# A change to a kernel

A Trainium2 kernel in raw Bass. Each change is traced through the code before it is run; then its result is given, and at the end why.

## The inputs

From the reference program:

~~~python
D_MODEL = 1024
BATCH = 1
SEQ = 256
DEPTH = 2
GRID_W = 64
CTX_LEN = 256
N_MIXERS = 2
N_MOD = 9
D_FF = 2816
GMLP_D_FF = 6 * D_MODEL
GMLP_HALF = GMLP_D_FF // 2
CHUNK = 128
GMLP_GROUPS = 8
HEAD_DIM = 128
N_HEADS = D_MODEL // HEAD_DIM
N_KV_HEADS = 2
Q_DIM = N_HEADS * HEAD_DIM
KV_DIM = N_KV_HEADS * HEAD_DIM
ROPE_THETA = 10000.0
Q_BLOCK = 128
LN_EPS = 1e-5
RMS_EPS = 1e-6
ALPHA = (2.0 * DEPTH) ** 0.25
BETA = (8.0 * DEPTH) ** -0.25
N_A = (DEPTH + 1) // 2
N_B = DEPTH // 2
EPS = 1e-6
NEG_INF = -1e30
HEAD_DIM_2 = 64
ATT_HEADS = 8
ATT_WIDTH = ATT_HEADS * HEAD_DIM_2
MOBA_BLOCK = 256
MOBA_TOPK = 3
MOBA_Q_CHUNK = 32
CONV_WIDTH = 256
CONV_GROUPS = 4
CONV_KERNEL = 31
GLA_HEADS = 4
GLA_DK = 64
GLA_DV = 64
GLA_KWIDTH = GLA_HEADS * GLA_DK
GLA_VWIDTH = GLA_HEADS * GLA_DV
GLA_GATE_RANK = 16
GLA_TAU = 16.0
GLA_CHUNK = 64
MIX_WIDTH = ATT_WIDTH + CONV_WIDTH + GLA_VWIDTH
FFN_RES = 0.5
_drawn_inputs = setup_inputs
def setup_inputs(seed=0):
    out = dict(first_inputs(seed))
    for name, value in second_inputs(seed + 1).items():
        if name != "x":
            out[name + "_2"] = value
    return out
def setup_inputs(seed=0):
    import zlib
    import numpy as np
    out = dict(_drawn_inputs(seed))
    spreads = {}
    factors = {'ctx': 4.063,
     'b_mod': 3.234,
     'gmlp_ln_g': 8.0,
     'gmlp_ln_b': 8.0,
     'gmlp_b_s': 8.0,
     'attn_q_norm': 8.0,
     'attn_k_norm': 8.0,
     'ffn1_norm_2': 5.497,
     'mix_norm_2': 3.299,
     'q_norm_2': 8.0,
     'k_norm_2': 8.0,
     'conv_b_2': 8.0,
     'conv_norm_g_2': 19.009,
     'conv_norm_b_2': 49.742,
     'gla_gate_b_2': 7.935,
     'gla_out_norm_2': 7.383,
     'ffn2_norm_2': 5.323}
    for name, (base, spread) in spreads.items():
        noise = np.random.default_rng([zlib.crc32(name.encode()), seed]).standard_normal(out[name].shape)
        drawn = base * np.exp(spread * noise) if base else spread * noise
        out[name] = __import__('jax').numpy.asarray(drawn.astype(out[name].dtype))
    for name, factor in factors.items():
        out[name] = (out[name] * factor).astype(out[name].dtype)
    return out
~~~

## The kernel

This version passes the check below. Parts that the changes do not touch are left out, as marked.

~~~python
from contextlib import ExitStack
import numpy as np
import concourse.bass as bass
from concourse import mybir
P = 128
B2 = 6
F32 = mybir.dt.float32
F32R = mybir.dt.float32r
I32 = mybir.dt.int32
ALU = mybir.AluOpType
ACT = mybir.ActivationFunctionType
AX = mybir.AxisListType
D = 1024
KD = D // P
T = 256
# ... lines 16 to 23 stand in the diff
GROUPS = {2: (12, 10), 1: (22,)}
GM_HALF = 3072
GM_UNITS = GM_HALF // 256
GM_FIRST = 4
SG_GROUPS = 8
# ... lines 29 to 40 left out
PI_BELOW = 3.1415925
CW = 256
LAST_TAKEN, LAST_LOADED = (0, 1, 3, 5), (0, 2, 4, 5)
ATT_UNITS = (4, 5, 0, 1, 2, 3)
ATT_MODS, ATT_LOADS = (1, 3), (5, 5, 9, 9)
# ... lines 46 to 52 stand in the diff
NEXT_MODS, NEXT_LOADS, NEXT_COLUMNS = (2, 2, 3, 3, 4, 4, 5, 5), (3, 3, 5, 5, 6, 6, 7, 7), (5, 7)
FF_COLUMNS = (10, 18)
NATURAL, MIXED = tuple(range(8)), (0, 1, 4, 5, 6, 7, 2, 3)
MIX_TAPS = (0, 0, 0, 6, 12, 18, 24, 31, 31, 31, 31, 31)
MIX_POOL_TAPS, MIX_DVE_TAPS = (7, 10, 24), (24, 28, 31)
def plan():
    subs = []
    for l in range(DEPTH):
# ... lines 61 to 63 left out
        subs.append(dict(block=1, layer=l, kind="ffn", part=0, streams=both, post=both))
        subs.append(dict(block=1, layer=l, kind=mixer, part=1, streams=both, post=(0,) if last else both))
        subs.append(dict(block=1, layer=l, kind="ffn", part=2, streams=(0,) if last else both,
                         post=(0,) if last else both))
    for l in range(DEPTH):
        for part, kind in enumerate(("ffn", "mix", "ffn")):
            subs.append(dict(block=2, layer=l, kind=kind, part=part, streams=(0,), post=(0,)))
    n = dict(unit=FIRST, inq=FIRST, h=FIRST, sg=0, group=0, half=0, pre=0, tr=0, mix=0, tile=0, hi=0, sqa=0, sqp=0)
    for i, s in enumerate(subs):
# ... lines 73 to 76 left out
        if s["block"] == 2:
            s["m"] = i - B2
# ... lines 79 to 82 left out
        if i <= B2:
            n["tr"] += ns
        if s["kind"] == "ffn" and s["block"] == 2:
            n["unit"] += 33
            n["inq"] += KF
            n["h"] += KF
            n["sg"] += KF
            n["tile"] += 7
        elif s["kind"] == "ffn":
            s["groups"] = GROUPS[ns]
            n["unit"] += KF + KF // 2
            n["inq"] += KF
            n["h"] += KF
            n["sg"] += KF
# ... lines 97 to 120 left out
        self.sem, self.names, self.at = sem, names.split(), 0
# ... lines 122 to 126 left out
        self.at = (self.at + 1) % len(self.names)
# ... lines 128 to 130 left out
    def __init__(self, eng, sem, start=0):
        self.eng, self.sem, self.n, self.loop = eng, sem, start, None
# ... lines 133 to 150 left out
def program(nc, ins, out, subs):
    u_end = subs[-1]["n_unit"] + dict(ffn=33, gmlp=36, attn=10, mix=16)[subs[-1]["kind"]]
    with ExitStack() as ctx:
        def sb(name, shape, dt=F32):
            return ctx.enter_context(nc.sbuf_tensor(name, shape, dt))
        def sem(name):
            return ctx.enter_context(nc.semaphore(name))
        modc = sb("modc", [P, 2, 3, 2, KD])
        prea = sb("prea", [P, 2, KD])
# ... lines 160 to 169 left out
        wh = sb("wh", [P, 2, 2048], F32R)
        wl = sb("wl", [P, 2, 2048], F32R)
# ... lines 172 to 178 left out
        sg = sb("sg", [P, 2, 512])
        ht = sb("ht", [P, 2, 512])
        wst = sb("wst", [P, SG_GROUPS, P])
        def alias(*shapes):
            with ExitStack() as a:
                return [a.enter_context(nc.sbuf_tensor(n, s, d)) for n, s, d in shapes]
        xh, xl = alias(("xh", [P, KD, 2 * T], F32R), ("xl", [P, KD, 2 * T], F32R))
        xh2, xl2, qt_t, kt_t, qeo, sc_t, states = alias(
            ("xh2", [P, KD, XS], F32R), ("xl2", [P, KD, XS], F32R), ("qt_t", [P, 2, T], F32), ("kt_t", [P, 2, T], F32),
            ("qeo", [P, 2, 2, T], F32), ("sc_t", [P, 8, P], F32), ("states", [P, 2, 3, P], F32))
        _, pt0, pt1 = alias(("before_pt0", [P, 2 * KD * XS], F32), ("pt0", [P, 2, 4, T], F32), ("pt1", [P, 2, 4, P], F32))
        p_b, p_c = ht[:].rearrange("p a (h q) -> p (a h) q", h=2), sg[:].rearrange("p a (h q) -> p (a h) q", h=4)
        lnp_flat, wst_flat = lnp[:].rearrange("p a b -> p (a b)"), wst[:].rearrange("p a b -> p (a b)")
        ch_t = lnp_flat[:, 0:576].rearrange("p (a b) -> p a b", a=2)
        cw_t = lnp_flat[:, 576:640].rearrange("p (a b) -> p a b", a=2)
        cacc = lnp_flat[:, 640:1152].rearrange("p (a b) -> p a b", a=2)
        ctok = lnp_flat[:, 1152:1664].rearrange("p (a b) -> p a b", a=2)
        rope_g = wst_flat[:, 0:512].rearrange("p (g n t f) -> p g n t f", g=2, n=4, t=TT)
        cg_t = wst_flat[0:32, 512:768]
# ... lines 198 to 203 stand in the diff
        zt = (zt0, zt1)
        by_one = (gate[:, 1], acc[:, 1])
        zm = (mraw[:, 0, 0], mraw[:, 1, 0])
        first_w, = alias(("first_w", [P, 6, 2, D], F32))
        ptmp, z = alias(("ptmp", [P, 2, KD, T], F32), ("z", [P, TT, D], F32))
        v, = alias(("v", [P, GM_UNITS, 2 * TT, CW], F32))
        gm_h, = alias(("gm_h", [P, 2 * GM_UNITS, 512], F32R))
        by_gm = (sg[:].rearrange("p a b -> p (a b)"), ht[:].rearrange("p a b -> p (a b)"))
# ... lines 212 to 214 left out
        ql, kvc, ptb, qt1, kt1, tm1 = alias(("ql", [P, TT, QKV], F32), ("kvc", [P, TT, 2 * KV_HEADS * HD], F32),
# ... lines 216 to 218 left out
        proj, om, gg, e1, e2, e3, kt, ke, hx = alias(
# ... lines 220 to 222 left out
        _, p_a = alias(("before_p_a", [P, TT * (3072 + D + 256)], F32), ("p_a", [P, 4, T], F32))
# ... lines 224 to 229 left out
        shift_col = sb("shift_col", [P, 2, 2])
# ... lines 231 to 247 left out
        ps = ctx.enter_context(nc.psum_tensor("ps", [P, 8, 512], F32))
        squares, turn_buf = om[:, :, 512:1024], om[:, :, 0:512]
        factor_q, factor_k = (nrm[:, i].rearrange("p (t h) -> p t h", t=TT) for i in range(2))
        tap_slot = [w[:, a, b * P:(b + 1) * P] for w in (sg, ht) for a in range(2) for b in range(4)]
        xT = x[:, 0].rearrange("p t d -> p (t d)").rearrange("p (k q) -> p k q", k=KD)
        sq = lnp_flat.rearrange("p (k q) -> p k q", k=KD)
        rstd_b = rope[:].rearrange("p t a d -> p (t a d)")
# ... lines 255 to 271 left out
        w_used = sem("w_used")
# ... lines 273 to 279 left out
        gate_ps, gate_row, gate_taken = sem("gate_ps"), sem("gate_row"), sem("gate_taken")
        pair_free = sem("pair_free")
        sg_ready, h_ready = sem("sg_ready"), sem("h_ready")
        y_tile = sem("y_tile")
        y_evac, y_half = sem("y_evac"), sem("y_half")
# ... lines 285 to 290 stand in the diff
        tr_first, tr_done = sem("tr_first"), sem("tr_done")
        tr_act, tr_dve = sem("tr_act"), sem("tr_dve")
        x_mod = sem("x_mod")
        pre_hi, pre_ready = sem("pre_hi"), sem("pre_ready")
        var_ready, rstd_ready = sem("var_ready"), sem("rstd_ready")
# ... lines 296 to 357 left out
            if s["block"] == 1:
                return (xh, xl) if two(s) else tuple(w[:, :, ONE_AT:ONE_AT + T] for w in (xh, xl))
            return (xh2, xl2)
        def inner_first(s, i):
            return INNER_AT[s["i"]] + i * (2 * T + INNER_STEP[s["i"]])
# ... lines 363 to 368 stand in the diff
            return [(n // 4, n % 4) for n, at in enumerate(table[s["i"] == 0]) if at == idx]
        def two_columns(s, idx):
            at = TWO_COLUMNS[s["i"] == 0]
            return at.index(idx) if idx in at else None
        def ahead(s, idx, table):
# ... lines 374 to 386 left out
        def sections(s, sec):
            return 2 * s["i"] + max(0, s["i"] - B2) + sec
        def order_in(s):
            return NATURAL if s["i"] == B2 else subs[s["i"] - 1]["order"]
# ... lines 391 to 394 left out
        def after(s):
            return subs[s["i"] + 1] if s["i"] + 1 < len(subs) else None
# ... lines 397 to 412 left out
        def _(sp):
# ... lines 414 to 423 left out
            def load(u, count, halves, by_column=False):
                slot = u % 2
                sp.wait_ge(wlo_done, count)
                for half, a in enumerate(halves):
# ... lines 428 to 433 left out
                    sp.dma_start(dst, a).then_inc(wraw_full[slot], 16)
            def first_phase(s, n, src, nxt, by_column=False):
                for idx in range(n):
# ... lines 437 to 443 left out
                    if idx == TWO_LOADS[False][0] and gm_end[0]:
                        sp.wait_ge(w_used, gm_end[0])
# ... lines 446 to 450 left out
            def phase(n, per, src, mods=None, by_column=False):
                u0 = unit[0]
                def body(idx, j, i):
                    load(u0 + j, idx + u0, src(idx), by_column)
                    if mods is not None:
                        if j == 1 and gm_end[0]:
                            sp.wait_ge(w_used, gm_end[0])
# ... lines 458 to 461 left out
            for full in wraw_full:
                sp.sem_inc(full, 16 * FIRST)
            for full in mraw_full:
                sp.sem_inc(full, 64)
            sp.sem_inc(bias_full, 32)
# ... lines 467 to 565 left out
        def _(pool):
# ... lines 567 to 578 left out
            def split(where, par, width):
                steps.link(pool.tensor_copy(hh[:, where], ht[:, par, 0:width]))
                pool.tensor_tensor(hl[:, where], ht[:, par, 0:width], hh[:, where].bitcast(F32), ALU.subtract)\
                    .then_inc(h_ready, 1)
            def split_h(s, n, q0, h0, width):
                def body(idx, j, i):
                    pool.wait_ge(pair_free, idx + (q0 + 2))
                    split(bass.ds(idx * width, width) if two(s) else inner_at(s, idx, j), (q0 + j) % 2, width)
                loop(pool, n, 2, body, steps, 2)
            def load_ln(at):
                pool.wait_ge(ln_used, at["i"] - 1)
                if at["i"] < 5:
                    pool.wait_ge(mcol_done, sections(subs[5 if at["i"] == 4 else at["i"] + 1], 1) + 1)
# ... lines 592 to 627 left out
            for s in subs:
                nxt = after(s)
                if s["block"] == 2:
                    if s["kind"] == "ffn":
                        for n in range(5, 8):
                            j = order_in(s)[n]
                            pool.wait_ge(xt_ready, 8 * s["m"] + n + 1)
                            pool.tensor_tensor(sq[:, j], xT[:, j], xT[:, j], ALU.mult).then_inc(sq_pool, 1)
# ... lines 636 to 642 left out
                if nxt and nxt["block"] == 2:
                    if nxt["i"] > B2:
                        pool.wait_ge(gain_used, nxt["i"] - B2)
# ... lines 646 to 650 left out
                if s["kind"] == "ffn" and s["block"] == 2:
                    pool.wait_ge(w_used, s["n_unit"])
                    def halves(idx, j, i):
                        pool.wait_ge(hidden, idx + (s["n_sg"] - subs[B2]["n_sg"] + 1))
                        split(inner_at(s, idx, j), j % 2, T)
                    loop(pool, KF, 2, halves, steps, 2)
                elif s["kind"] == "ffn":
# ... lines 658 to 660 left out
                    for g, n in enumerate(s["groups"]):
                        pool.wait_ge(w_used, s["n_unit"] + 18 * g)
# ... lines 663 to 666 left out
                elif s["kind"] == "gmlp":
# ... lines 668 to 673 left out
                    for m in range(2 * GM_UNITS):
                        if m == 2 * GM_FIRST:
                            load_ln(s)
                            pool.wait_ge(w_used, s["n_unit"] + GM_UNITS + 2 * GM_FIRST)
# ... lines 678 to 680 left out
                        pool.tensor_tensor(lo, ht[:, m % 2], hi.bitcast(F32), ALU.subtract).then_inc(h_ready, 1)
# ... lines 682 to 716 left out
        def _(act):
            steps = Steps(act, astep)
            def split_next(u, i=0, each=0):
                slot = (u + 1) % 2
                act.wait_ge(wraw_full[slot], i * (16 * each) + 32 * ((u + 1) // 2 + 1))
                act.wait_ge(w_used, i * each + u)
                act.activation(wh[:, slot], wraw[:, slot], ACT.Copy).then_inc(whi_done, 1)
# ... lines 724 to 735 left out
            act.activation(svec[:], cvec[:], ACT.Silu).then_inc(svec_ready, 1)
            act.sem_inc(whi_done, FIRST)
            act.wait_ge(wraw_full[0], 16 * FIRST + 32)
            act.activation(wh[:, 0], wraw[:, 0], ACT.Copy).then_inc(whi_done, 1)
            now = [xh, xl]
            def prepare_half(s, k, c, source=None):
# ... lines 742 to 745 left out
                for kc in range(4):
                    last = act.activation(ptmp[:, c, kc], ps[:, 4 * c + kc // 2, (kc % 2) * T:(kc % 2 + 1) * T], ACT.Identity,
                                          bias=modc[:, s["i"] % 2, 0, c, kc:kc + 1], scale=prea[:, c, kc:kc + 1])
                last.then_inc(tr_act, 1)
                split_input(r, c)
            def split_input(r, c):
                for half, ready in enumerate((tr_act, tr_dve)):
                    act.wait_ge(ready, r + 1)
                    act.activation(now[0][:, 4 * half:4 * half + 4, c * T:(c + 1) * T], ptmp[:, c, 4 * half:4 * half + 4],
                                   ACT.Copy).then_inc(pre_hi, 1)
            def arrive(s):
                pre, shift = prea[:, 0], modc[:, s["i"] % 2, 0, 0]
                act.wait_ge(x_mod, s["i"] + 1)
                if s["kind"] == "mix":
                    for n, j in enumerate(order_in(s)):
                        act.wait_ge(xt_ready, 8 * s["m"] + n + 1)
                        act.activation(sq[:, j], xT[:, j], ACT.Square).then_inc(sq_act, 1)
                    for n, j in enumerate(order_in(s)):
                        act.wait_ge(t_ready, s["n_mix"] * 8 + n + 1)
                        act.activation(xh2[:, j, 0:T], sq[:, j], ACT.Identity, bias=shift[:, j:j + 1]).then_inc(hi_ready, 1)
                    return
                xf = halves_of(s)[0]
                act.activation(xf[:, :, T:XW], shift.unsqueeze(2).broadcast_to([P, KD, XW - T]), ACT.Copy).then_inc(hi_ready, 1)
                for n, j in enumerate(order_in(s)):
                    act.wait_ge(xt_ready, 8 * s["m"] + n + 1)
                    act.activation(xf[:, j, 0:T], xT[:, j], ACT.Copy, scale=pre[:, j:j + 1]).then_inc(hi_ready, 1)
                    if n < 5:
                        act.activation(sq[:, j], xT[:, j], ACT.Square).then_inc(sq_act, 1)
            for s in subs:
# ... lines 775 to 784 left out
                elif s["i"] == B2:
                    arrive(s)
                if s["kind"] == "ffn" and s["block"] == 2:
                    u0, q0 = s["n_unit"], s["n_inq"]
                    b0 = s["n_sg"] - subs[B2]["n_sg"]
                    split_next(u0)
                    for i in range(32):
                        if u0 + i + 2 < u_end:
                            split_next(u0 + i + 1)
                        if i == 0:
                            act.wait_ge(rb_ps, s["m"] + 1)
# ... lines 796 to 806 stand in the diff
                    for g, n in enumerate(s["groups"]):
                        q0 = s["n_inq"] + m0
                        def evac(idx, j, i):
                            pair = (q0 + j) % 2
                            act.wait_ge(w_used, idx + (u0 + 1))
                            act.wait_ge(pair_free, idx + q0)
                            act.activation(sg[:, pair, 0:W], ps[:, 2 * pair, 0:W], ACT.Silu).then_inc(sg_ready, 1)
# ... lines 814 to 823 left out
                elif s["kind"] == "gmlp":
                    u0, q0 = s["n_unit"], s["n_inq"]
                    def gelu(idx, j, i):
                        pair = (q0 + j) % 2
                        act.wait_ge(w_used, idx + (u0 + 1))
# ... lines 829 to 831 left out
                        op.then_inc(pair_free, 1)
# ... lines 833 to 837 left out
                    for n in (GM_FIRST, GM_UNITS - GM_FIRST):
                        for i in range(first, first + n):
                            split_next(u1)
                            u1 += 1
                            act.wait_ge(w_used, u1)
                            act.wait_ge(pair_free, q1 + i + 1)
                            if i == GM_FIRST:
                                act.wait_ge(by_free, 1)
                            for r in range(2):
                                act.activation(sg[:, r], ps[:, 2 * ((q1 + i) % 2) + r], ACT.Gelu).then_inc(sg_ready, 1)
# ... lines 848 to 851 left out
                elif s["kind"] == "attn":
                    u0, q0 = s["n_unit"], s["n_inq"]
                    def unit(i, split=True):
                        if i and split:
                            split_next(u0 + i)
                        if i < 6:
                            act.wait_ge(w_used, u0 + i + 1)
# ... lines 859 to 864 left out
                            op.then_inc(pair_free, 1)
                            act.wait_ge(pair_free, q0 + i + 2)
# ... lines 867 to 922 left out
                elif s["kind"] == "mix":
# ... lines 924 to 927 left out
                    def unit(i, split=True):
# ... lines 929 to 933 left out
                        if i < 12:
                            act.wait_ge(w_used, u0 + i + 1)
                            at = MIX_UNITS[i] * CW
                            src = ps[:, i % 2].rearrange("p (t c) -> p t c", t=TT)
                            if i == 1:
                                stage("sig", act.activation(hx[:], src, ACT.Sigmoid))
                                act.sem_inc(pair_free, 1)
                            elif i == 11:
                                stage("silu", act.activation(gg[:], src, ACT.Silu))
                                act.sem_inc(pair_free, 1)
                            else:
                                act.activation(proj[:, :, at:at + CW], src, ACT.Copy).then_inc(pair_free, 1)
# ... lines 946 to 960 left out
                    def square(g):
                        act.wait_ge(pair_free, q0 + 3 + 2 * g + 2)
# ... lines 963 to 971 left out
                    def high(name, chunk, banks):
# ... lines 973 to 1045 left out
        def _(dve):
            steps = Steps(dve, vstep)
            steps.link(dve.memset(st[:], 0.0))
            dve.sem_inc(wlo_done, FIRST + 1)
            dve.sem_inc(pair_free, FIRST + 1)
            dve.sem_inc(h_ready, FIRST + 1)
            dve.sem_inc(w_used, FIRST)
            dve.sem_inc(mod_used, 2 + 8)
            steps.link(dve.memset(biasrow[:], 0.0))
            dve.sem_inc(bias_used, 1 + 2)
# ... lines 1056 to 1106 left out
            def split_next(u, i=0, each=0):
                slot = (u + 1) % 2
# ... lines 1109 to 1128 left out
            def factors(s):
                b, nc_ = s["i"] % 2, len(conds(s))
                dve.wait_ge(mcol_done, sections(s, 1) + 1)
                if unscaled(s):
                    dve.wait_ge(col_full, 32 * s["i"])
                    one, shift = modc[:, b, 1, 0:nc_], modc[:, b, 0, 0:nc_]
                    g, bias = (lncol[:, k].unsqueeze(1).broadcast_to([P, nc_, KD]) for k in range(2))
# ... lines 1136 to 1149 left out
            now = [xh, xl]
# ... lines 1151 to 1178 left out
            def take_y(s, streams, bank0, u, first, tiles=None, by=zt):
                n = TT * len(streams)
                if tiles is None:
                    dve.wait_ge(w_used, u)
                for i in range(n):
# ... lines 1184 to 1187 left out
                    elif tiles is not None:
                        dve.wait_ge(w_used, u)
# ... lines 1190 to 1193 left out
                    if i == TT - 1 < n - 1:
                        dve.sem_inc(y_half, 1)
                    if i == n - 1:
                        dve.sem_inc(y_evac, 1)
# ... lines 1198 to 1215 left out
            def layer_norm(c):
# ... lines 1217 to 1223 left out
                dve.tensor_scalar(rstd[:], mv[:, :, 1], LN_EPS, None, ALU.add).then_inc(var_ready, 1)
# ... lines 1225 to 1230 left out
                dve.sem_inc(x_ready, 1)
            def border(s, nxt, u, tiles, by):
                added = []
                def take(i):
# ... lines 1235 to 1237 left out
                    else:
                        dve.wait_ge(w_used, u)
# ... lines 1240 to 1242 left out
                    if i == TT - 1:
                        dve.sem_inc(y_half, 1)
                    elif i == 2 * TT - 1:
                        dve.sem_inc(y_evac, 1)
# ... lines 1247 to 1260 left out
            def take_chunk(s, n):
# ... lines 1262 to 1265 left out
                else:
                    dve.wait_ge(w_used, s["n_unit"] + (16 if s["kind"] == "mix" else 33))
                y = ps[:, 4 + j // 2, j % 2 * T:j % 2 * T + T] if s["kind"] == "mix" else ps[:, j, 0:T]
                dve.scalar_tensor_tensor(out=xT[:, j], in0=y, scalar=modc[:, s["i"] % 2, 2, 0, j:j + 1], in1=xT[:, j],
                                         op0=ALU.mult, op1=ALU.add).then_inc(xt_ready, 1)
# ... lines 1271 to 1275 left out
            def low_chunk(s, n):
# ... lines 1277 to 1284 left out
                dve.scalar_tensor_tensor(out=xf_lo[:, j, 0:T], in0=src, scalar=by, in1=xf[:, j, 0:T].bitcast(F32),
                                         op0=op, op1=ALU.subtract).then_inc(lo_ready, 1)
            def mean_square(s):
                dve.wait_ge(ss_ready, s["m"] + 1)
                bank = 0 if s["kind"] == "mix" else 7
                dve.tensor_scalar(rstd[:], ps[:, bank, 0:TT], 1.0 / D, RMS_EPS, ALU.mult, ALU.add).then_inc(var_ready, 1)
# ... lines 1291 to 1321 left out
            def enter(s):
# ... lines 1323 to 1325 left out
                for j in range(8):
                    dve.tensor_scalar(xT[:, j], ps[:, j // 2, j % 2 * T:j % 2 * T + T], lncol[:, 0, j:j + 1], lncol[:, 1, j:j + 1],
                                      ALU.mult, ALU.add).then_inc(xt_ready, 1)
# ... lines 1329 to 1334 left out
            def ask_factors(sums, d):
                steps.link(dve.tensor_scalar(sums, sums, 1.0 / d, RMS_EPS, ALU.mult, ALU.add))
                dve.sem_inc(var_ready, 1)
                n_power[0] += 1
            def rope_tables():
# ... lines 1340 to 1354 left out
                dve.sem_inc(ang_ready, 1)
# ... lines 1356 to 1361 left out
            dve.sem_inc(x_ready, len(subs[0]["streams"]))
            nc_ = len(conds(subs[0]))
            for sec in range(2):
# ... lines 1365 to 1371 left out
                dve.tensor_tensor(gate[0:nc_, sec], ps[0:nc_, 4 + 2 * sec:6 + 2 * sec].rearrange("p a b -> p (a b)"),
                                  gate[0:nc_, sec], ALU.add).then_inc(first_rows, 1)
                dve.wait_ge(cols_ready, sec + 1)
                dve.tensor_copy(modc[:, 0, sec, 0:nc_], ps[:, 4 + 2 * sec, 0:nc_ * KD].rearrange("p (k c) -> p c k", c=nc_))\
                    .then_inc(mcol_done, 1)
                if sec == 0:
                    dve.wait_ge(whi_done, FIRST + 1)
                    dve.tensor_tensor(wl[:, 0], wraw[:, 0], wh[:, 0].bitcast(F32), ALU.subtract).then_inc(wlo_done, 1)
            for s in subs:
# ... lines 1381 to 1392 left out
                elif s["i"] == B2:
                    enter(s)
                if s["kind"] == "ffn" and s["block"] == 2:
                    u0, q0 = s["n_unit"], s["n_inq"]
                    def take(i):
                        pair = i % 2
                        dve.wait_ge(w_used, u0 + i + 1)
                        dve.tensor_copy(shift_col[:, pair], ps[:, 2 * pair:2 * pair + 2, T])
                        dve.tensor_tensor(sg[:, pair, 0:T], ps[:, 2 * pair, 0:T], rstd_b, ALU.mult).then_inc(a_ready, 1)
                        dve.tensor_tensor(ht[:, pair, T:2 * T], ps[:, 2 * pair + 1, 0:T], rstd_b, ALU.mult).then_inc(pair_free, 1)
                    def product(i):
                        pair = i % 2
                        dve.wait_ge(sg_ready, s["n_sg"] + i + 1)
                        dve.wait_ge(h_ready, s["n_h"] + i)
                        dve.wait_ge(pair_free, q0 + i + 2)
                        dve.scalar_tensor_tensor(out=ht[:, pair, 0:T], in0=ht[:, pair, T:2 * T], scalar=shift_col[:, pair, 1:2],
                                                 in1=sg[:, pair, T:2 * T], op0=ALU.add, op1=ALU.mult).then_inc(hidden, 1)
                    def squares_summed():
                        dve.wait_ge(sq_act, s["n_sqa"] + 5)
# ... lines 1412 to 1430 stand in the diff
                            if i in FF_COLUMNS:
                                mod_end(nxt, FF_COLUMNS.index(i))
                            if i == 26:
                                mod_end(nxt, 2, 0, 384)
                            for sec, q in ff_mods(i):
# ... lines 1436 to 1438 left out
                elif s["kind"] == "ffn":
# ... lines 1440 to 1442 left out
                    for g, n in enumerate(s["groups"]):
                        q0, h0 = s["n_inq"] + m0, s["n_h"] + m0
                        g0 = s["n_sg"] + m0
                        def evac(idx, j, i):
                            pair = (q0 + j) % 2
                            dve.wait_ge(sg_ready, idx + (g0 + 1))
                            dve.wait_ge(h_ready, idx + h0)
                            dve.tensor_tensor(ht[:, pair, 0:W], ps[:, 2 * pair + 1, 0:W], sg[:, pair, 0:W], ALU.mult)\
                                .then_inc(pair_free, 1)
# ... lines 1452 to 1469 left out
                        elif s["i"] == 3:
                            for i in range(n):
                                split_next(u0 + i)
                                for sec, q in ahead(s, i, NEXT_MODS):
                                    mod_unit(subs[5], sec, q)
# ... lines 1475 to 1492 left out
                        if g == 0 and unscaled(s):
                            dve.sem_inc(ln_used, 1)
# ... lines 1495 to 1500 left out
                elif s["kind"] == "gmlp":
                    u0, q0 = s["n_unit"], s["n_inq"]
                    def stats(idx, j, i):
                        dve.wait_ge(pair_free, idx + (q0 + 2))
# ... lines 1505 to 1522 left out
                    dve.tensor_scalar(gm_rstd[:], gm_mv[:, :, 1], LN_EPS, None, ALU.add).then_inc(var_ready, 1)
# ... lines 1524 to 1530 left out
                    def gated(i):
# ... lines 1532 to 1542 left out
                        for r in range(2):
                            steps.wait(m - 1 + r)
                            dve.wait_ge(h_ready, s["n_h"] + 2 * i + r)
# ... lines 1546 to 1549 left out
                        for r in range(2):
                            steps.wait(n - 1 + r)
                            dve.wait_ge(sg_ready, s["n_sg"] + 2 * i + r + 1)
                            dve.tensor_tensor(ht[:, r], ht[:, r], sg[:, r], ALU.mult).then_inc(gm_ht, 1)
                        dve.wait_ge(gm_ht, 2 * i + 2)
                        dve.sem_inc(pair_free, 1)
# ... lines 1556 to 1558 left out
                    for g, n in enumerate((GM_FIRST, GM_UNITS - GM_FIRST)):
# ... lines 1560 to 1571 left out
                        if g == 0:
                            dve.sem_inc(ln_used, 1)
                        u1 += n
                        if g == 0:
                            take_y(s, s["post"], 0, u1, True, s["n_tile"], by_gm)
                            dve.sem_inc(by_free, 1)
# ... lines 1578 to 1684 left out
                elif s["kind"] == "mix":
# ... lines 1686 to 1753 left out
                    def low(name, chunk, banks):
# ... lines 1755 to 1901 left out
        def _(pe):
            def parts(w_hi, w_lo, x_hi, x_lo):
                return (w_hi, x_hi), (w_lo, x_hi), (w_hi, x_lo)
# ... lines 1905 to 1973 left out
            def begin_two(s, part):
                u0, q0 = s["n_unit"], s["n_inq"]
                for c in range(2):
# ... lines 1977 to 1981 left out
                    for i in range(2):
                        pe.wait_ge(wlo_done, u0 + i + 2)
                        pe.wait_ge(pair_free, q0 + i)
                        m = part(i, c, 2 * (s["n_tr"] + c) + 1 if i == 0 else None)
                        if c:
                            m.then_inc(w_used, 1)
# ... lines 1988 to 2001 left out
            now = [xh, xl]
# ... lines 2003 to 2012 left out
            def features_phase(n, u0, q0, width, per, mods=None):
                def body(idx, j, i):
                    slot, pair = (u0 + j) % 2, (q0 + j) % 2
                    pe.wait_ge(wlo_done, idx + (u0 + 2))
                    pe.wait_ge(pair_free, idx + q0)
                    for r in range(2):
                        m = features(slot, 2 * pair + r, r, slice(0, width), width)
                    m.then_inc(w_used, 1)
# ... lines 2021 to 2046 left out
            def out_pair(u, chunk0, ready, nxt, halves=None):
                for c in range(2):
                    for i in range(2):
                        slot = (u + i) % 2
# ... lines 2051 to 2067 left out
                        if c:
                            m.then_inc(w_used, 1)
            def out_unit(u, count, width, bank0, chunk0, ready, start=False, stop=False, halves=None, late=None, first=0):
                slot = u % 2
# ... lines 2072 to 2087 left out
                m.then_inc(w_used, 1)
# ... lines 2089 to 2101 left out
            for n in range(8):
# ... lines 2103 to 2110 left out
                if n == 2:
                    pe.wait_ge(ws_full, 16)
                    for g in range(SG_GROUPS):
                        m = pe.transpose(ps[:, g // 4, (g % 4) * P:(g % 4 + 1) * P],
                                         ht[:, g // 4, (g % 4) * P:(g % 4 + 1) * P], ident[:])
                        if g % 4 == 3:
                            m.then_inc(wst_ps, 1)
                if n == 7:
                    pe.wait_ge(wst_ready, 2)
                    pe.wait_ge(x_full, 16)
                    transposes(subs[0], 0)
# ... lines 2122 to 2129 left out
            transposes(subs[0], 1)
            for s in subs:
# ... lines 2132 to 2139 left out
                elif s["i"] == B2:
# ... lines 2141 to 2145 left out
                now[:] = halves_of(s)
                if s["kind"] == "ffn" and s["block"] == 2:
                    u0, q0, order = s["n_unit"], s["n_inq"], order_in(s)
                    def squares_over_features():
                        pe.wait_ge(sq_summed, s["n_sqp"] // 3 + 1)
                        for t in range(TT):
                            for c in range(2):
                                m = pe.matmul(ps[:, 7, t:t + 1], sq[:, c, t * P:(t + 1) * P], ones[:, 0:1], start=c == 0, stop=c == 1)
                        m.then_inc(ss_ready, 1)
                    for i in range(KF):
                        slot, pair = (u0 + i) % 2, i % 2
                        pe.wait_ge(wlo_done, u0 + i + 2)
                        pe.wait_ge(pair_free, q0 + i)
                        for r in range(2):
# ... lines 2160 to 2168 stand in the diff
                        if i == 0:
                            squares_over_features()
                        if nxt and i in FF_COLUMNS:
                            columns(nxt, FF_COLUMNS.index(i))
                    for i in range(KF // 2):
                        u = u0 + KF + i
                        slot = u % 2
                        pe.wait_ge(wlo_done, u + 2)
                        pe.wait_ge(h_ready, s["n_h"] + 2 * i + 3)
# ... lines 2178 to 2181 left out
                        for n, j in enumerate((4, 5, 6, 7, 0, 1, 2, 3) if i == 0 else s["order"]):
                            if i == 0 and n == 4:
                                pe.wait_ge(pair_free, q0 + KF + 1)
                            for kk in range(2):
                                w = slice(kk * D + j * P, kk * D + (j + 1) * P)
                                h = slice(inner_first(s, i) + kk * T, inner_first(s, i) + (kk + 1) * T)
                                for p, (a, b) in enumerate(parts(wh[:, slot, w], wl[:, slot, w], hh[:, h], hl[:, h])):
                                    m = pe.matmul(ps[:, j, 0:T], a, b, start=i == kk == p == 0, stop=i == KF // 2 - 1 and kk == 1 and p == 2,
# ... lines 2190 to 2192 left out
                            if i == KF // 2 - 1 and n < 7:
                                m.then_inc(y_tile, 1)
                            elif n == 7:
                                m.then_inc(w_used, 1)
                            if i == KF // 2 - 1 and n > 2 and nxt and nxt["kind"] == "mix":
                                chunk_squares(nxt, n - 3)
                elif s["kind"] == "ffn":
# ... lines 2200 to 2202 left out
                    for g, n in enumerate(s["groups"]):
                        if both and g == 0:
# ... lines 2205 to 2210 left out
                            for i in range(2, n):
                                pe.wait_ge(wlo_done, u0 + i + 2)
                                pe.wait_ge(pair_free, q0 + i)
# ... lines 2214 to 2217 left out
                                m.then_inc(w_used, 1)
                                if s["i"] == 0 and i == 3:
                                    gate_rows(s)
                        elif s["i"] == 3:
                            pe.wait_ge(y_half, s["n_half"] + g)
                            for i in range(n):
                                pe.wait_ge(wlo_done, u0 + i + 2)
                                pe.wait_ge(pair_free, s["n_inq"] + m0 + i)
# ... lines 2226 to 2229 left out
                                m.then_inc(w_used, 1)
# ... lines 2231 to 2237 left out
                        elif s["i"] == 3:
                            pe.wait_ge(mcol_done, sections(subs[5], 1) + 1)
                        out_phase(n // 2, u0 + n, W, 0 if both else 4,
                                  lambda i: pe.wait_ge(h_ready, s["n_h"] + m0 + 2 * i + 3),
                                  late=((2, 3, 0, 1), lambda: pe.wait_ge(pair_free, s["n_inq"] + m0 + n + 1)) if both else None,
# ... lines 2243 to 2246 left out
                elif s["kind"] == "gmlp":
# ... lines 2248 to 2256 left out
                    for i in range(2, GM_UNITS):
                        pe.wait_ge(wlo_done, u0 + i + 2)
                        pe.wait_ge(pair_free, q0 + i)
                        tokens_of(i, (0, 1), None, two_columns(s, i)).then_inc(w_used, 1)
# ... lines 2261 to 2264 left out
                    for g, n in enumerate((GM_FIRST, GM_UNITS - GM_FIRST)):
                        pe.wait_ge(y_half, s["n_half"] + g)
                        for i in range(first, first + n):
                            pair = (q1 + i) % 2
                            pe.wait_ge(wlo_done, u1 + 2)
                            pe.wait_ge(pair_free, q1 + i)
                            for r in range(2):
                                m = features(u1 % 2, 2 * pair + r, r, slice(0, 2 * T), 2 * T, False)
                            m.then_inc(w_used, 1)
                            u1 += 1
                            pe.wait_ge(pair_free, q1 + i + 1)
# ... lines 2276 to 2289 left out
                        pe.wait_ge(sg_ready, s["n_sg"] + 2 * (first + n))
                        out_phase(n, u1, 2 * T, 0, lambda i: pe.wait_ge(h_ready, s["n_h"] + 2 * first + 2 * i + 3),
                                  lambda m, t: [w[:, t * P:(t + 1) * P] for w in gm_halves(2 * first + m)],
                                  late=((0, 1, 2, 3), lambda: pe.wait_ge(pair_free, q1 + first + n + 1)), paired=nxt if g == 1 else None)
                        u1 += n
                        first += n
                elif s["kind"] == "attn":
                    u0, q0 = s["n_unit"], s["n_inq"]
                    def unit(i):
                        pe.wait_ge(wlo_done, u0 + i + 2)
                        pe.wait_ge(pair_free, q0 + i)
                        for t in range(TT):
                            m = token_tile((u0 + i) % 2, ps[:, i % 2, t * CW:(t + 1) * CW], slice(t * P, (t + 1) * P))
                        m.then_inc(w_used, 1)
# ... lines 2304 to 2319 left out
                    def scores(h):
                        AA.wait(pe, "kt" if h == 0 else "qt_%d" % (h // 2), 0)
                        if h == 0:
                            AA.wait(pe, "qt_0", 0)
                            pe.wait_ge(pair_free, q0 + 1 + 2)
                        elif h == 1:
                            pe.wait_ge(pair_free, q0 + 5 + 2)
# ... lines 2327 to 2386 left out
                elif s["kind"] == "mix":
                    u0, q0, turn = s["n_unit"], s["n_inq"], s["n_mix"]
                    def unit(i):
                        pe.wait_ge(wlo_done, u0 + i + 2)
                        pe.wait_ge(pair_free, q0 + i)
# ... lines 2392 to 2403 left out
                        m.then_inc(w_used, 1)
                    def evacuated(i):
                        pe.wait_ge(pair_free, q0 + i + 2)
# ... lines 2407 to 2618 left out
~~~

## The check

Each version is built for the chip and then run in the instruction-level simulator with its race detector on. The run must end, and the outputs must be finite and agree with the reference within bounds. A version can fail by a data race, a semaphore race, a deadlock, NaN or inf, wrong values, a read of memory that it has not written, or a refusal by the build. The simulator fills memory that was never written with NaN and refuses most reads of bytes that still belong to an earlier tile. The race detector takes semaphore waits and drains, with what follows from them, as order. Queue order serves between TensorE's matmuls and transposes, except in the row-tile case below; on another engine it does not order a compute instruction's write after an earlier compute instruction's read, whatever the distance. It also counts as data races, when nothing orders them, two engines on one PSUM bank and 32-partition quadrant, reads included; two matmuls from different row tiles of one tiling mode into one bank and quadrant; and two Pool instructions in which different Q7 cores both read or both write the same 16 partitions, the cores being counted from each operand's start partition. A wait on an engine's compute instruction covers its earlier compute instructions. Most reads of SBUF or PSUM bytes last written under another tensor's name are refused, padding included.

## Change 1, to the kernel above

~~~diff
--- before.py
+++ after.py
@@ -16,8 +16,9 @@
 TT = T // P
 XW, XS = T + 2, T + 16
 ONE_AT = 48
-INNER_AT = {5: 0, 6: 48, 8: 0, 9: 48, 11: 0}
-INNER_STEP = {5: 4, 6: 0, 8: 16, 9: 0, 11: 4}
+INNER_AT = {5: 0, 6: 304, 8: 304, 9: 304, 11: 304}
+INNER_STEP = {5: 0, 6: 0, 8: 0, 9: 0, 11: 0}
+EARLY = 4
 DEPTH = 2
 D_FF = 2816
 KF = D_FF // P
@@ -46,7 +47,7 @@
 MIX_UNITS = (6, 7, 0, 1, 2, 3, 8, 9, 10, 4, 5, 11)
 MIX_OUT = (3, 2, 0, 1)
 MIX_MODS = (1, 2, 3, 4, 5, 6, 7, 8, 9, 10, 12, 13)
-FF_MODS = (2, 4, 6, 8, 10, 12, 14, 16, 18, 20, 22, 24)
+FF_MODS = (5, 6, 7, 9, 11, 12, 14, 16, 18, 20, 22, 24)
 TWO_MODS = {True: (4, 4, 5, 5, 6, 7, 7, 8, 9, 10, 10, 11), False: (2, 3, 3, 4, 5, 6, 7, 7, 8, 9, 10, 11)}
 TWO_LOADS = {True: (5, 6, 7, 7, 8, 9, 9, 10, 11, 11, 12, 12), False: (3, 4, 5, 6, 7, 8, 9, 9, 10, 11, 11, 12)}
 TWO_COLUMNS = {True: (7, 10), False: (6, 10)}
@@ -198,6 +199,7 @@
         pool_term, dve_taps = wst_flat[:, 768:1024], wst_flat[:, 512:768]
         q2, k2 = (w[:, 1].rearrange("p (a b) -> p a b", a=4) for w in (gate, acc))
         sb("place_of_inputs", [P, 2 * KD * 2 * T])
+        _, yh, yl = alias(("before_y", [P, 2 * KD * XS + 48], F32), ("yh", [P, KD, T], F32R), ("yl", [P, KD, T], F32R))
         hh, hl = alias(("hh", [P, 12 * 512], F32R), ("hl", [P, 12 * 512], F32R))
         _, zt0, _, zt1 = alias(("hh_", [P, 10 * 512], F32), ("zt0", [P, D], F32),
                                ("hl_", [P, 10 * 512], F32), ("zt1", [P, D], F32))
@@ -285,6 +287,7 @@
         x_ready, xt_ready = sem("x_ready"), sem("xt_ready")
         hi_ready, lo_ready = sem("hi_ready"), sem("lo_ready")
         sq_act, sq_pool, sq_summed = sem("sq_act"), sem("sq_pool"), sem("sq_summed")
+        y_scaled, y_high, y_ready = sem("y_scaled"), sem("y_high"), sem("y_ready")
         hidden, ss_ready, rb_ps, rb_ready, a_ready = sem("hidden"), sem("ss_ready"), sem("rb_ps"), sem("rb_ready"), sem("a_ready")
         t_ready = sem("tmp_ready")
         fin_tr, out_ready = sem("fin_tr"), sem("out_ready")
@@ -363,6 +366,8 @@
         def inner_at(s, idx, j):
             half = INNER_STEP[s["i"]] // 2
             return bass.ds(idx * (T + half) + (INNER_AT[s["i"]] - j % 2 * half), T)
+        def late(s):
+            return (s["n_sg"] - subs[B2]["n_sg"]) // KF
         def ff_mods(idx):
             return [(n // 4, n % 4) for n, at in enumerate(FF_MODS) if at == idx]
         def two_mods(s, idx, table=TWO_MODS):
@@ -796,11 +801,21 @@
                             act.activation(rstd_b, ps[:, 6, 0:T], ACT.Copy).then_inc(rb_ready, 1)
                         if i < KF:
                             pair = i % 2
-                            act.wait_ge(a_ready, b0 + i + 1)
+                            if i < EARLY:
+                                act.wait_ge(a_ready, EARLY * late(s) + i + 1)
+                            else:
+                                act.wait_ge(w_used, u0 + i + 1)
                             if b0 + i > 1:
                                 act.wait_ge(hidden, b0 + i - 1)
-                            act.activation(sg[:, pair, T:2 * T], sg[:, pair, 0:T], ACT.Silu, bias=shift_col[:, pair, 0:1])\
-                                .then_inc(sg_ready, 1)
+                            if i < EARLY:
+                                act.activation(sg[:, pair, T:2 * T], sg[:, pair, 0:T], ACT.Silu, bias=shift_col[:, pair, 0:1])\
+                                    .then_inc(sg_ready, 1)
+                            else:
+                                act.activation(sg[:, pair, T:2 * T], ps[:, 2 * pair, 0:T], ACT.Silu).then_inc(sg_ready, 1)
+                        for n in range(4 * i, 4 * i + 4) if i < 2 else ():
+                            j = order_in(s)[n]
+                            act.wait_ge(y_scaled, 8 * late(s) + n + 1)
+                            act.activation(yh[:, j], sq[:, j], ACT.Identity, bias=modc[:, s["i"] % 2, 0, 0, j:j + 1]).then_inc(y_high, 1)
                 elif s["kind"] == "ffn":
                     W = T * len(s["streams"])
                     m0, u0 = 0, s["n_unit"]
@@ -1412,19 +1427,41 @@
                         dve.wait_ge(sq_pool, s["n_sqp"] + 3)
                         steps.link(dve.tensor_tensor(sq[:, 0:4], sq[:, 0:4], sq[:, 4:8], ALU.add))
                         dve.tensor_tensor(sq[:, 0:2], sq[:, 0:2], sq[:, 2:4], ALU.add).then_inc(sq_summed, 1)
+                    def product_late(i):
+                        pair = i % 2
+                        dve.wait_ge(sg_ready, s["n_sg"] + i + 1)
+                        dve.wait_ge(h_ready, s["n_h"] + i)
+                        dve.tensor_tensor(ht[:, pair, 0:T], ps[:, 2 * pair + 1, 0:T], sg[:, pair, T:2 * T], ALU.mult).then_inc(hidden, 1)
+                        dve.wait_ge(hidden, KF * late(s) + i + 1)
+                        dve.sem_inc(pair_free, 1)
+                    def scaled(n):
+                        j = order_in(s)[n]
+                        dve.scalar_tensor_tensor(out=sq[:, j], in0=xT[:, j], scalar=prea[:, 0, j:j + 1], in1=rstd_b,
+                                                 op0=ALU.mult, op1=ALU.mult).then_inc(y_scaled, 1)
+                    def low_scaled(n):
+                        j = order_in(s)[n]
+                        dve.wait_ge(y_high, 8 * late(s) + n + 1)
+                        dve.scalar_tensor_tensor(out=yl[:, j], in0=sq[:, j], scalar=modc[:, s["i"] % 2, 0, 0, j:j + 1],
+                                                 in1=yh[:, j].bitcast(F32), op0=ALU.add, op1=ALU.subtract).then_inc(y_ready, 1)
                     squares_summed()
                     split_next(u0)
                     mean_square(s)
                     for i in range(32):
-                        if 0 < i < KF:
+                        if 0 < i < EARLY:
                             take(i)
                         if i < 31:
                             split_next(u0 + i + 1)
                         if i == 0:
                             dve.wait_ge(rb_ready, s["n_sqp"] // 3 + 1)
                             take(0)
-                        if i < KF:
+                        if i < EARLY:
                             product(i)
+                        elif i < KF:
+                            product_late(i)
+                        for n in range(4 * i - 4, 4 * i) if i in (1, 2) else ():
+                            low_scaled(n)
+                        for n in range(4 * i, 4 * i + 4) if i < 2 else ():
+                            scaled(n)
                         if i == 1 and s["i"] == B2:
                             mod_end(s, 2)
                         if nxt:
@@ -2160,9 +2197,13 @@
                             for n, k in enumerate(order):
                                 if i == r == 0:
                                     pe.wait_ge(lo_ready, 8 * s["m"] + n + 1)
+                                if i == EARLY and r == 0:
+                                    pe.wait_ge(y_ready, 8 * late(s) + n + 1)
                                 at = slice(k * CW + r * P, k * CW + (r + 1) * P)
-                                for p, (a, b) in enumerate(parts(wh[:, slot, at], wl[:, slot, at], now[0][:, k, 0:XW], now[1][:, k, 0:XW])):
-                                    m = pe.matmul(ps[:, 2 * pair + r, 0:XW], a, b, start=n == p == 0, stop=n == KD - 1 and p == 2)
+                                width = XW if i < EARLY else T
+                                high, low = (w[:, k, 0:width] for w in (now if i < EARLY else (yh, yl)))
+                                for p, (a, b) in enumerate(parts(wh[:, slot, at], wl[:, slot, at], high, low)):
+                                    m = pe.matmul(ps[:, 2 * pair + r, 0:width], a, b, start=n == p == 0, stop=n == KD - 1 and p == 2)
                             if i == 1 and r == 0:
                                 rows_of_factors(s)
                         m.then_inc(w_used, 1)
~~~

### Trace

1. Hunks in order.
 - Constants: `INNER_AT` becomes 304 for subs 6, 8, 9, 11 and 0 for sub 5; all `INNER_STEP` become 0. `EARLY = 4`. This moves slices in `hh`/`hl`.
 - `FF_MODS`: moves modulation units to later trips.
 - Aliases: new `yh`, `yl` [P, 8, 256] F32R behind `before_y`, placed after `sb("place_of_inputs", ...)`.
 - Semaphores `y_scaled`, `y_high`, `y_ready`.
 - `late(s)`: ordinal of a block-2 ffn.
 - ACT: Silu from `sg` for i < 4, from PSUM bank `2 * pair` later; writes `yh` from `sq`.
 - DVE: `product_late`, `scaled` (writes `sq`), `low_scaled` (writes `yl`).
 - PE: units 4 to 21 read `yh`/`yl` at width 256 instead of `now` at width 258.

2. Inner slices. For block 2, `inner_at` gives `idx * 256 + 304` and `inner_first(s, i)` gives `304 + i * 512`. Unit 0 is 304:560, unit 7 is 2096:2352, unit 21 is 5680:5936. The tile has 12 * 512 = 6144 columns, so it is in bounds and writer and reader agree. Sub 5 uses 0:5632. Reuse of one position between subs 8 and 9 is held by `pool.wait_ge(w_used, s["n_unit"])`, since the last matmul of each earlier unit carries `w_used`. This closes.

3. Where do `yh` and `yl` lie? `alias` enters the tensors in its own ExitStack and leaves it, so each alias group starts at the current top of the allocation. `xh`, `xh2` and `before_pt0` are aliased before `place_of_inputs` is reserved, hence they lie inside it. `hh, hl` are aliased after it, hence they start just beyond its 2 * 8 * 512 = 8192 words. The new line is also after the reservation, so `before_y` starts at the same address as `hh`, not at the address of `xh2`.

4. Offsets in words from the start of `hh`: `before_y` has 2 * 8 * 272 + 48 = 4400 words, so `yh` is 4400:6448 and `yl` is 6448:8496. `hh` is 0:6144 and `hl` is 6144:12288. Thus `yh` covers `hh` columns 4400:6144 and `hl` columns 0:304, and `yl` covers `hl` columns 304:2352. Those last columns are exactly hidden units 0 to 7: chunk k of `yl` has the bytes of unit k of `hl`.
 A start at the inputs' base would have put the end of `yl` at 8496 - 8192 = 304, just under the new `INNER_AT`. The printed line order does not give that start.

5. Is there an order that makes the sharing harmless? Trace sub 6, with `order_in` = NATURAL and `late` = 0.
 - DVE trip 0: `take(0)`, then `product(0)` increments `hidden` to 1, then `scaled(0..3)`.
 - Pool unit 0: `pool.wait_ge(hidden, idx + ... + 1)` is `hidden >= 1`. `split` then writes `hh[:, 304:560]` and `hl[:, 304:560]`, the latter being `yl[:, 0]`, and increments `h_ready`.
 - ACT after its trip 0: waits `y_scaled >= 1`, writes `yh[:, 0]`, increments `y_high`.
 - DVE trip 1: `take(1)` waits `w_used`; `split_next`; `product(1)`; then `low_scaled(0)` waits `y_high >= 1` and writes `yl[:, 0]`.

6. Does DVE trip 1 wait for Pool's unit 0? `product(1)` waits `h_ready >= n_h + 1`. The counter starts at `FIRST + 1` while `n_h` starts at `FIRST`, so before unit 0's split it already stands at `n_h + 1`. Only `product(2)` requires `n_h + 2`. Its other waits are `whi_done`, `sg_ready`, `pair_free` and `w_used`, raised by ACT, by DVE itself and by PE. ACT trip 1 has no `hidden` wait, since `b0 + i > 1` is false. PE units 0 and 1 wait on weights, `lo_ready`, `pair_free`, `sq_summed` and `rstd_ready`, none of which follows this split. `y_high` follows `y_scaled` alone. So Pool's write of `hl[:, 304:560]` and DVE's write of `yl[:, 0]` are ordered by nothing printed, in either direction.

7. Middle trips. PE unit 4 waits `y_ready >= 8 * late(s) + n + 1`, then reads `yl[:, n]`, and units 5 to 21 read all eight chunks again. Pool writes hidden unit 5 after `product_late(5)`, over `yl[:, 5]`, while PE reads that chunk for unit 6 and later. Pool waits only for `hidden`. Late trips: `hh` units 16 to 21 at 4400:5936 fall on `yh`, still read by PE up to unit 21. Even on a lucky schedule PE would read bytes last written as `hl`, or the second projection would read `hl` unit 0 last written as `yl`.

8. Remaining places. `scaled` overwrites `sq` after PE's square sums: `mean_square` waits `ss_ready` first, so this closes. ACT reads bank `2 * pair` after `w_used >= u0 + i + 1`. `product_late` reads bank `2 * pair + 1`, waits its own `hidden`, then increments `pair_free`; its `sg_ready` wait covers ACT's read, so PE's next write to both banks is ordered. One PSUM operand per Vector instruction is legal by the Trainium skill's PSUM page. `a_ready` now rises 4 per ffn, matching `EARLY * late(s) + i + 1`. Whether `FF_MODS` agrees with the loader is in left-out lines.

9. Ranking. The arithmetic, semaphore counts and banks of the new scheme close. The placement does not: `yl` shares bytes with `hl` units 0 to 7. The earliest conflict is in sub 6, trip 1, Pool's `hl` unit 0 against DVE's `yl[:, 0]`, unordered on every schedule. The refused stale-name reads come at PE unit 4 or later. The forecast is a data race in SBUF.

Verdict before the run: it fails with a data race (chance of passing: 4 in 100).

### Result

The version failed with a data race.

~~~text
RaceCondition: Single-core race (core 0)
WRITE(hl) without proper synchronization with prior op WRITE(yl) which is DVE instruction #1228, but this WRITE is only synchronized with DVE instructions through #1218.
Prior Instruction I-7734 : DVE TensorScalarPtr wait:S[y_high]>=1 out=[dt.float32r@yl_set:[[2048, 128], [1, 256]]] in=[dt.float32@lnp_set:[[2048, 128], [1, 256]], dt.float32@modc_set:[[96, 128], [1, 1]], dt.float32@yh_set:[[2048, 128], [1, 256]]] op0=AluOpType.add reverse0=False op1=AluOpType.subtract reverse1=False apply_transpose=False is_tensor_scalar_addr=False is_scalar_tensor_tensor=True is_tensor_tensor_scan=False negate_second_output=False  update:S[y_ready]++1
Current Instruction I-2482 :  PL TensorTensor out=[dt.float32r@hl_set:R[Pool_tmp_2483][[6144, 128], [1, 256]]] in=[dt.float32@ht_set:[[1024, 128], [1, 256]], dt.float32@hh_set:R[Pool_tmp_2477][[6144, 128], [1, 256]]] op=AluOpType.subtract  update:S[h_ready]++1
~~~

## Trying a fix

Steps 4 to 6 found this. Prior `I-7734`, DVE #1228 waiting `y_high` >= 1, is `low_scaled(0)` writing `yl[:, 0]`; current `I-2482` is Pool's `split` into `hl`, covered only through #1218. `yh` and `yl` must be aliased before `place_of_inputs` is reserved.

~~~diff
--- before.py
+++ after.py
@@ -199,6 +199,6 @@
         pool_term, dve_taps = wst_flat[:, 768:1024], wst_flat[:, 512:768]
         q2, k2 = (w[:, 1].rearrange("p (a b) -> p a b", a=4) for w in (gate, acc))
+        _, yh, yl = alias(("before_y", [P, 2 * KD * XS + 48], F32), ("yh", [P, KD, T], F32R), ("yl", [P, KD, T], F32R))
         sb("place_of_inputs", [P, 2 * KD * 2 * T])
-        _, yh, yl = alias(("before_y", [P, 2 * KD * XS + 48], F32), ("yh", [P, KD, T], F32R), ("yl", [P, KD, T], F32R))
         hh, hl = alias(("hh", [P, 12 * 512], F32R), ("hl", [P, 12 * 512], F32R))
         _, zt0, _, zt1 = alias(("hh_", [P, 10 * 512], F32), ("zt0", [P, D], F32),
~~~

From the inputs' base, `yh` is 4400:6448 and `yl` 6448:8496, above `xh2` and `xl2`, which end at 4352. Beyond the 8192 reserved words `yl` takes only `hh` columns 0:304, and the inner slices of subs 6, 8, 9 and 11 begin at 304. New sharing with `pt0`, `qt_t` and the mixer's tiles is likely separated by the sublayer hand-over, though left-out lines decide it. The moved modulation units are the other risk. Passing is likely. Chance of passing: 90 in 100.

The patched version passed the check.

The pass confirms that the position of the `yh`/`yl` alias was the fault; the patched version was not run on a chip. The patch cures it by separating the bytes and gives up no part of the change. It adds no wait. The forecast's "likely separated by the sublayer hand-over" was a guess at left-out lines; the check found no fault in that sharing, nor in the moved `FF_MODS`. No other place needs mending.

## Why change 1 failed

The rule comes from the code: `alias` reserves nothing, so a group laid out after `sb("place_of_inputs", ...)` begins where `hh` begins. Before the change the block-2 `ffn` read its inputs from `xh2` and `xl2`, inside the reservation, and its hidden units lay beyond it, so no semaphore had to order the two.

On a chip, Pool's later `hl` writes would replace `yl` chunks that PE still reads up to unit 21, and the Trainium skill's architecture page says that engines synchronize only through semaphores: harm, not run.

The trace in hindsight. The forecast of the trace was right. Steps 3 and 4 decided it by placing `before_y` at the start of `hh`, and step 6 found the very pair that the message names. Recounts agree: unit 16 of `hh` starts at 304 + 4096 = 4400, and chunk 5 of `yl` and unit 5 of `hl` both start at column 1584. The second fault of step 7, PE reading overwritten `yl` and `yh`, rests on the same placement, and the patched version passes without it. Step 8 left `FF_MODS` against the loader open, on left-out lines; the patched version keeps those values, so the check accepts them. Step 4 also saw correctly that, from the inputs' base, `yl` would end at `hh` column 304, just where `INNER_AT` 304 lets the hidden units begin.

To carry over. When a change adds tensors that overlay an allocation by position, compute their offsets from the allocator's top at that very line, before or after the reservation, and compare the ranges with every live neighbour.
